# A change to a kernel

A Trainium2 kernel in raw Bass. Each change is traced through the code before it is run; then its result is given, and at the end why.

## The inputs

From the reference program:

~~~python
D_MODEL = 1024
BATCH = 1
SEQ = 256
DEPTH = 2
CHUNK = 64
PLE_DIM = 256
EPS = 1e-6
N_EVEN = (DEPTH + 1) // 2
N_ODD = DEPTH // 2
MIX_WIDTH = D_MODEL
A_HEADS = 8
A_HEAD_DIM = MIX_WIDTH // 2 // A_HEADS
A_WIDTH = A_HEADS * A_HEAD_DIM
GMLP_BLOCK = 128
B_WIDTH = MIX_WIDTH - A_WIDTH
CONV_W = 3
AB_IN = 2 * A_WIDTH + 3 * B_WIDTH
C_HEAD_DIM = 128
C_HEADS = D_MODEL // C_HEAD_DIM
C_WIDTH = C_HEADS * C_HEAD_DIM
D_FF = ((8 * D_MODEL // 3 + 127) // 128) * 128
N_EXPERTS = 8
TOP_K = 2
E_FF = 7 * D_MODEL // 2
kernel_name = "hybrid_gmlp_shortconv_hgrn2_moe_trunk"
_drawn_inputs = setup_inputs
def setup_inputs(seed: int = 0) -> dict:
    key = jax.random.key(seed)
    ks = iter(jax.random.split(key, 32))
    f32 = jnp.float32
    def nrm(shape, scale):
        return jax.random.normal(next(ks), shape, f32) * scale
    return {
        "x": nrm((BATCH, SEQ, D_MODEL), 1.0),
        "p": nrm((DEPTH, BATCH, SEQ, PLE_DIM), 1.0),
        "norm_g": 1.0 + nrm((DEPTH, 4, D_MODEL), 0.1),
        "w_in_ab": nrm((N_EVEN, D_MODEL, AB_IN), D_MODEL ** -0.5),
        "a_ln_g": 1.0 + nrm((N_EVEN, A_WIDTH), 0.1),
        "a_ln_b": nrm((N_EVEN, A_WIDTH), 0.1),
        "a_ws": nrm((N_EVEN, A_HEADS, GMLP_BLOCK, GMLP_BLOCK), GMLP_BLOCK ** -0.5),
        "a_bs": 1.0 + nrm((N_EVEN, A_HEADS, GMLP_BLOCK), 0.1),
        "b_conv": nrm((N_EVEN, CONV_W, B_WIDTH), CONV_W ** -0.5),
        "w_out_ab": nrm((N_EVEN, MIX_WIDTH, D_MODEL), MIX_WIDTH ** -0.5),
        "ffn_w_gu": nrm((N_EVEN, D_MODEL, 2 * D_FF), D_MODEL ** -0.5),
        "ffn_w_down": nrm((N_EVEN, D_FF, D_MODEL), D_FF ** -0.5),
        "w_in_c": nrm((N_ODD, D_MODEL, 4 * C_WIDTH), D_MODEL ** -0.5),
        "lb_param": nrm((DEPTH, C_WIDTH), 0.5),
        "c_onorm_g": 1.0 + nrm((N_ODD, C_WIDTH), 0.1),
        "w_out_c": nrm((N_ODD, C_WIDTH, D_MODEL), C_WIDTH ** -0.5),
        "w_router": nrm((N_ODD, D_MODEL, N_EXPERTS), D_MODEL ** -0.5),
        "b_router": nrm((N_ODD, N_EXPERTS), 0.01),
        "e_w_gu": nrm((N_ODD, N_EXPERTS, D_MODEL, 2 * E_FF), D_MODEL ** -0.5),
        "e_w_down": nrm((N_ODD, N_EXPERTS, E_FF, D_MODEL), E_FF ** -0.5),
        "ple_w_proj": nrm((DEPTH, PLE_DIM, D_MODEL), PLE_DIM ** -0.5),
        "ple_w_gate": nrm((DEPTH, D_MODEL, D_MODEL), D_MODEL ** -0.5),
    }
def setup_inputs(seed=0):
    import zlib
    import numpy as np
    out = dict(_drawn_inputs(seed))
    spreads = {}
    factors = {}
    for name, (base, spread) in spreads.items():
        noise = np.random.default_rng([zlib.crc32(name.encode()), seed]).standard_normal(out[name].shape)
        drawn = base * np.exp(spread * noise) if base else spread * noise
        out[name] = __import__('jax').numpy.asarray(drawn.astype(out[name].dtype))
    for name, factor in factors.items():
        out[name] = (out[name] * factor).astype(out[name].dtype)
    return out
~~~

## The kernel

This version passes the check below. Parts that the changes do not touch are left out, as marked.

~~~python
from contextlib import ExitStack
import concourse.bass as bass
from concourse import mybir
ALU = mybir.AluOpType
ACT = mybir.ActivationFunctionType
AXX = mybir.AxisListType.X
F32 = mybir.dt.float32
F32R = mybir.dt.float32r
BF16 = mybir.dt.bfloat16
I32 = mybir.dt.int32
U8 = mybir.dt.uint8
P = 128
# ... lines 13 to 19 left out
def trunk(nc, x_d, pT_d, columns_d, norm_g, w_in_ab, a_ln_g, a_ln_b, wsT_d, w_out_ab, ffn_w_gu,
# ... lines 21 to 23 left out
    T = SEQ // P
    KT = D // P
    HK = KT // 2
    FF = ffn_w_down.shape[1]
    FB = FF // 256
    E = e_w_down.shape[1]
    EF = e_w_down.shape[2]
    EU = EF // N
    ITEM = 6 * EU
    XTRA = T * P * 2 // (P + 1)
    ITEMS = E + XTRA
# ... lines 35 to 40 left out
    G_PLE0 = G_FFN + 3 * FB
    G_INC = G_PLE0 + 5
    G_OUTC = G_INC + 16
    G_MOE = G_OUTC + 4
    assert G_MOE % RING == 0 and ITEM % RING == 0 and G_MOE % RAW == 0
    with ExitStack() as ctx:
        def sb(name, shape, dt=F32):
            return ctx.enter_context(nc.sbuf_tensor(name, shape, dt))
        def sem(name):
            return ctx.enter_context(nc.semaphore(name))
# ... lines 51 to 63 left out
        before = sb("before", [P, P])
# ... lines 65 to 80 left out
        PS = ctx.enter_context(nc.psum_tensor("PS", [P, 8, N], F32))
# ... lines 82 to 118 left out
        acc = area(0, 2).rearrange("p (t n) -> p t n", t=T)
# ... lines 120 to 129 left out
        by_rank = spare[:, 66:66 + 2 * T].rearrange("p (k t) -> p k t", k=2)
# ... lines 131 to 134 left out
        x_full = [sem(f"x_full{t}") for t in range(T)]
        raw_full = [(sem(f"raw_full{i}a"), sem(f"raw_full{i}b")) for i in range(RING)]
        hi_done, lo_done, used = sem("hi_done"), sem("lo_done"), sem("used")
        gain_full, gain_free = sem("gain_full"), sem("gain_free")
        columns_full, router_full, ws_full, ln_full, p_full = (
            sem("columns_full"), sem("router_full"), sem("ws_full"), sem("ln_full"), sem("p_full"))
        consts, seg_in = sem("consts"), sem("seg_in")
        s_wsE, s_wr = sem("wsT_ready"), sem("wr_split")
        xT_psum, xT_act, xT_ready = sem("xT_psum"), sem("xT_act"), sem("xT_ready")
        xn_ready = sem("xn_ready")
        ss_ready, rstd_ready = sem("ss_ready"), sem("rstd_ready")
        y_squared = sem("y_squared")
        x_ready, y_half = sem("x_ready"), sem("y_half")
        v_gelu, vn_ready, xb_ready, c_ready, bg_ready, u_ready = (
            sem("v_gelu"), sem("vn_ready"), sem("xb_ready"), sem("c_ready"), sem("bg_ready"), sem("u_ready"))
        cT_psum, cT_ready, bgT_psum, yb_ready, gm_done, ya_ready = (
            sem("cT_psum"), sem("cT_ready"), sem("bgT_psum"), sem("yb_ready"), sem("gm_done"), sem("ya_ready"))
        yT_psum, ybT_ready, yb_act, ya_act, yaT_ready = sem("yT_psum"), sem("ybT_ready"), sem("yb_act"), sem("ya_act"), sem("yaT_ready")
        silu_done, h_ready, cur_step = sem("silu_done"), sem("h_ready"), sem("cur_step")
        hT_psum, hT_act, hT_ready = sem("hT_psum"), sem("hT_act"), sem("hT_ready")
        pT_act, pT_ready = sem("pT_act"), sem("pT_ready")
        gate_act = sem("gate_act")
        f_evac, q_evac, i_evac, g_evac = (
            sem("f_evac"), sem("q_evac"), sem("i_evac"), sem("g_evac"))
        fT_psum, fT_act, k_ready, qT_psum, qT_act = (
            sem("fT_psum"), sem("fT_act"), sem("k_ready"), sem("qT_psum"), sem("qT_act"))
        qk_ready, at_done = sem("qk_ready"), sem("at_done")
        o_done, o_sq, o_ready = sem("o_done"), sem("o_sq"), sem("o_ready")
        exp_ask, exp_done = sem("exp_ask"), sem("exp_done")
        lg_done, lg_max, lg_exp, sel_cnt, cnt_done, table_ready = (
            sem("lg_done"), sem("lg_max"), sem("lg_exp"), sem("sel_cnt"), sem("cnt_done"), sem("table_ready"))
        sel_ready, tsel_psum, selT_ready = sem("sel_ready"), sem("tsel_psum"), sem("selT_ready")
        gat_done, xg_act, xg_ready = sem("gathered"), sem("xg_act"), sem("xg_ready")
        ye_act, ye_ready, sc_done, acc_done = sem("ye_act"), sem("ye_ready"), sem("scattered"), sem("acc_done")
        x_stored, src_psum, src_ready, x_rows = sem("x_stored"), sem("src_psum"), sem("src_ready"), sem("x_rows")
# ... lines 170 to 175 stand in the diff
        def raw_slot(g):
            return g % RAW if g < G_MOE else g % RING
        def raw_part(g, s):
            k = raw_slot(g)
            return raw[:, k, s * HW:(s + 1) * HW] if k < RAW else more_raw[k - RAW][:, s * HW:(s + 1) * HW]
        def raw_count(g, turns):
            if g < G_MOE:
                return turns * (16 * RING // RAW) + 16 * (g // RAW + 1)
            return turns * 16 + 16 * ((g - G_MOE) // RING + 1 + (G_MOE // RAW if g % RING < RAW else 0))
        def tile_bank(t, final):
            return 4 - 3 * t if final else 4 + 2 * t
        embed_banks = ((0, 1, 2, 3), (0, 3, 6, 7))
        Y_OUT, Y_FFN, Y_PLE0, Y_OUTC, Y_MOE, Y_PLE1 = 0, 2, 5, 7, 9, 10
        ROOT = D ** -0.5
        assert ROOT == 2.0 ** -5
        def level_bank(n):
            return 4 + 2 * (n % 2)
        def x_count(stage, t, c):
            return 2 * (stage * T + t) + c + 1
        def rstd(n, t):
            return ss[:, 6 + t:7 + t] if n == 0 else lbc[:, 2, 2 * (n - 1) + t:2 * (n - 1) + t + 1]
        def y_rstd(t):
            return lbc[:, 2, 6 + t:7 + t]
        block = ctx.enter_context(nc.Block())
        @block.sync
        def _(sp):
# ... lines 202 to 227 left out
            with sp.Fori(0, (FB - 1) // 2) as it:
# ... lines 229 to 231 left out
            load_down(G_PLE0 - 1, FB - 1)
            def load_proj(layer, g, turns=0):
                load(g, ple_w_proj[layer].rearrange("(p r) n -> p (r n)", p=P), turns)
            def load_gate(layer, g, turns=0):
                for j in range(4):
                    load(g + j, ple_w_gate[4 * layer + j], turns)
# ... lines 238 to 249 left out
            def unit_gu(g, e, u, turns, first=False):
                for q in range(4):
                    if first and q == RAW:
                        sp.wait_ge(o_ready, T)
                    src = e_w_gu[bass.ds(e, 1), bass.ds(u * 4 + q, 1), :, :]
                    load(g + q, src.rearrange("e g p n -> p (e g n)"), turns, first and q < RAW)
# ... lines 256 to 259 left out
            def load_item(i, e, following):
                with sp.Fori(0, EU - 1) as u:
                    unit_gu(G_MOE + 4, e, u + 1, i * EU + u)
                    unit_down(G_MOE + 8, e, u, i * EU + u)
                if following is not None:
                    unit_gu(G_MOE + ITEM - 2, following, 0, i * EU)
# ... lines 266 to 269 left out
            unit_gu(G_MOE, 0, 0, 0, True)
# ... lines 271 to 274 left out
            last_item = sp.value_load(itab[0:1, 0:1], min_val=E - 1, max_val=ITEMS - 1)
            with sp.If(last_item > E - 1):
                with sp.Fori(E - 1, last_item) as i:
# ... lines 278 to 280 left out
            e = sp.value_load(itab[0:1, bass.ds(last_item - (E - 2), 1)], min_val=0, max_val=E - 1)
            load_item(last_item, e, None)
            load_gate(1, G_MOE + 1, last_item * EU + EU)
# ... lines 284 to 290 left out
        def _(pool):
            count = [0]
            def step(ins):
                count[0] += 1
                ins.then_inc(pool_step, 1)
                pool.wait_ge(pool_step, count[0])
# ... lines 297 to 331 left out
            last_item = pool.value_load(itab[0:1, 0:1], min_val=E - 1, max_val=ITEMS - 1)
            def write_rows(i):
                pool.wait_ge(dst_ready, i + 1)
                pool.wait_ge(y_evac, i + 1)
                pool.sem_inc(y_seen, 1)
                pool.indirect_dma_start(ybuf[:, :], bass.IndirectOffsetOnAxis(ap=dst, axis=0), yo,
                                        None).then_inc(rows_written, 16)
            with pool.Fori(0, last_item) as i:
                pool.wait_ge(src_ready, i + 1)
                pool.wait_ge(gat_done, i * 2 + 2)
                pool.sem_inc(y_seen, 1)
                pool.indirect_dma_start(xg_rows, None, xbuf[:, :], bass.IndirectOffsetOnAxis(ap=origin, axis=0)).then_inc(x_rows, 16)
                write_rows(i)
            write_rows(last_item)
            pool.wait_ge(rows_written, last_item * 16 + 16)
            pool.wait_ge(gat_done, last_item * 2 + 2)
            pool.sem_inc(y_seen, 1)
            pool.dma_start(acc, ybuf[0:SEQ, :].rearrange("(t p) n -> p t n", p=P)).then_inc(y_loaded, 16)
            pool.dma_start(xn[:, :, :], ybuf[SEQ:ROWS, :].rearrange("(t p) n -> p t n", p=P)).then_inc(y_loaded, 16)
        @block.tensor
        def _(pe):
# ... lines 353 to 358 left out
            def part(g, s, t, pair, h, first, last):
                for j in (2 * s, 2 * s + 1):
                    r = slice(j * N, (j + 1) * N)
                    tok = slice(t * P, (t + 1) * P)
                    m = split_matmul(PS[:, banks_of[pair][t], :], xT_hi[:, HK * h + j, tok], xT_lo[:, HK * h + j, tok],
                                     w_hi[:, g % RING, r], w_lo[:, g % RING, r],
                                     first and j == 0, last and j == HK - 1)
                return m
            def half_granule(g, pair, h, first, last, turns=0):
                for s in range(2):
                    pe.wait_ge(lo_done, turns * 2 * RING + (2 * g + s + 1))
                    for t in range(T):
                        m = part(g, s, t, pair, h, first, last)
                    m.then_inc(used, 1)
            def seg(g, pair, h, t, first, last, ready=None, closing=False, turns=0):
                if ready is not None:
                    pe.wait_ge(xT_ready, 2 * (ready + t) + h + 1)
                for s in range(2):
                    if t == 0:
                        pe.wait_ge(lo_done, turns * 2 * RING + (2 * g + s + 1))
                    m = part(g, s, t, pair, h, first, last)
                    if t == T - 1:
                        m.then_inc(used, 1)
                if closing and t == 0:
                    m.then_inc(y_half, 1)
            def tile_by_tile(granules, ready, turn=(), closing=False, turns=0):
                for t in range(T):
                    for g, pair, h, first, last in granules:
                        if g == granules[-1][0] and t < len(turn):
                            turn[t]()
                        seg(g, pair, h, t, first, last, ready, closing and last, turns)
# ... lines 390 to 474 left out
            def ffn_down(g, n, turns=0, first=False):
                pe.wait_ge(hT_ready, n)
                for r in range(2):
# ... lines 478 to 481 left out
                    m.then_inc(used, 1)
            def ffn_last(g, n):
                pe.wait_ge(hT_ready, n)
                pe.wait_ge(lo_done, 2 * g + 2)
                for t in range(T):
                    for c in range(2):
                        for r in range(2):
                            m = down_part(g, r, c, t, False, r == 1)
                            if t == T - 1 and c == 1:
                                m.then_inc(used, 1)
                        if not (t == T - 1 and c == 1):
                            m.then_inc(y_half, 1)
            def gu_seg(k, t):
                seg(G_FFN + k, k // 2, k % 2, t, k % 2 == 0, k % 2 == 1, T)
            for k in range(3):
                gu_seg(k, 0)
            turn_x(0, 1)
            gu_seg(3, 0)
            for k in range(3):
                gu_seg(k, 1)
            ffn_turn(1, 0)
            gu_seg(3, 1)
            ffn_down(G_FFN + 4, 1, 0, True)
            ffn_turn(2, 1)
            ffn_gu(G_FFN + 5, 2)
            ffn_down(G_FFN + 7, 2)
            ffn_turn(3, 2)
            with pe.Fori(0, (FB - 3) // 2) as it:
                for j in range(2):
                    ffn_gu(G_FFN + 8 + 3 * j, 3 + j, it)
# ... lines 512 to 518 stand in the diff
                        a_hi, a_lo = (v[:, kk * T + t, :] for v in pT_split[layer])
# ... lines 520 to 526 stand in the diff
                             xt, [lambda: turn_x(stage, 1, final)] + following, True, turns)
            pe.wait_ge(pT_ready, 1)
            proj_half(0, G_PLE0, 0)
            turn_x(1, 0)
            proj_half(0, G_PLE0, 1)
            ple_gate(G_PLE0 + 1, 1, 2 * T, [lambda: turn_x(2, 0)], False)
            def proj(n, evac=None):
                c, h = n // 2, n % 2
                if evac:
                    pe.wait_ge(*evac)
                half_granule(G_INC + n, c % 2, h, h == 0, h == 1)
            def turn_heads(src, signal):
                for hd in range(HEADS):
                    for t in range(T):
                        c = (hd % 2) * SEQ + t * P
                        m = pe.transpose(PS[:, 4 + hd // 2, c:c + P], src[:, t, hd * P:(hd + 1) * P], ident[:, :])
                    if hd % 2:
                        m.then_inc(signal, 1)
            def level(n):
                pe.wait_ge(qk_ready, n + 1)
                for hd in range(HEADS):
                    for t in range(T):
                        tok = slice(t * P, (t + 1) * P)
                        if n == 0:
                            c = (hd % 2) * SEQ + t * P
                            m = pe.matmul(PS[:, 4 + hd // 2, c:c + P], kT[:, hd, tok], qT[:, hd, tok],
# ... lines 553 to 634 left out
            pe.matmul(PS[:, 1, 2 * E:3 * E], ones[:, :], chosen[:, 1, :], start=False, stop=True,
                      skip_group_check=True).then_inc(cnt_done, 1)
            def gather(half):
                for k in range(HK * half, HK * (half + 1)):
                    for t in range(T):
                        m = pe.matmul(PS[:, 6 + half, (k % 4) * P:(k % 4 + 1) * P], xn[:, t, k * P:(k + 1) * P],
                                      sel[:, t, :], start=(t == 0), stop=(t == T - 1), skip_group_check=True)
                m.then_inc(gat_done, 1)
            def turn_sel():
                for t in range(T):
                    m = pe.transpose(PS[:, 3, t * P:(t + 1) * P], sel[:, t, :], ident[:, :])
                m.then_inc(tsel_psum, 1)
            def turn_src():
                for t in range(T):
                    m = pe.matmul(PS[:, 3, 1:2], sel[:, t, :], token[:, t:t + 1], start=(t == 0), stop=(t == T - 1),
                                  skip_group_check=True)
                m.then_inc(src_psum, 1)
            def turn_xg(n):
                pe.wait_ge(x_rows, n * 16)
                for k in range(KT):
                    m = pe.transpose(PS[:, 6 + k // HK, (k % HK) * P:(k % HK + 1) * P], xg_rows[:, k * P:(k + 1) * P], ident[:, :])
                    if k % HK == HK - 1:
                        m.then_inc(gat_done, 1)
            def turn_rows():
                pe.matmul(PS[:, 3, 0:1], ident[:, :], marks[:, 3:4], start=True, stop=False, skip_group_check=True)
                for t in range(T):
# ... lines 661 to 668 stand in the diff
                        for j in range(HK):
                            if j % 2 == 0:
                                pe.wait_ge(lo_done, turns * 2 * RING + (2 * (g + 2 * side + h) + j // 2 + 1))
                            r = slice(j * N, (j + 1) * N)
                            s = (g + 2 * side + h) % RING
                            m = split_matmul(PS[:, side, :], xT_hi[:, HK * h + j, 0:P], xT_lo[:, HK * h + j, 0:P],
                                             w_hi[:, s, r], w_lo[:, s, r], h == 0 and j == 0, h == 1 and j == HK - 1)
                            if j % 2:
                                m.then_inc(used, 1)
            def unit_turn(n):
                pe.wait_ge(h_ready, n)
                hv = hh.rearrange("p (j q r) -> p j r q", j=2, r=2)
                for j in range(2):
                    for r in range(2):
                        c = (j * 2 + r) * P
                        m = pe.transpose(PS[:, 2, c:c + P], hv[:, j, r, :], ident[:, :])
                m.then_inc(hT_psum, 1)
            def unit_down(g, n, last, turns, first=False):
                pe.wait_ge(hT_ready, n)
                for j in range(2):
                    for r in range(2):
                        pe.wait_ge(lo_done, turns * 2 * RING + (2 * (g + j) + r + 1))
                        for c in range(2):
                            a = slice((j * 2 + r) * P, (j * 2 + r + 1) * P)
                            w = slice(r * D + c * N, r * D + (c + 1) * N)
                            s = (g + j) % RING
                            m = split_matmul(PS[:, 4 + c, :], hT_hi[:, a], hT_lo[:, a],
                                             w_hi[:, s, w], w_lo[:, s, w], first and j == 0 and r == 0,
                                             last and j == 1 and r == 1)
                        m.then_inc(used, 1)
            def last_down(g, n, turns):
                pe.wait_ge(hT_ready, n)
                for j, r, c in ((0, 0, 0), (0, 0, 1), (0, 1, 0), (0, 1, 1), (1, 0, 0), (1, 1, 0), (1, 0, 1), (1, 1, 1)):
                    if c == 0:
                        pe.wait_ge(lo_done, turns * 2 * RING + (2 * (g + j) + r + 1))
                    a = slice((j * 2 + r) * P, (j * 2 + r + 1) * P)
                    w = slice(r * D + c * N, r * D + (c + 1) * N)
                    s = (g + j) % RING
                    m = split_matmul(PS[:, 4 + c, :], hT_hi[:, a], hT_lo[:, a], w_hi[:, s, w], w_lo[:, s, w],
                                     False, j == 1 and r == 1)
                    if c == 1:
                        m.then_inc(used, 1)
# ... lines 711 to 723 stand in the diff
                def unit(u):
                    unit_gu(G_MOE + 4, i * EU + u)
                    unit_down(G_MOE + 8, i * EU + u + (FB + 1), False, i * EU + u)
                    unit_turn(i * EU + u + (FB + 2))
                with pe.Fori(1, EU - 2) as u:
                    unit(u)
                if not last:
# ... lines 731 to 736 stand in the diff
                    pe.wait_ge(dst_ready, i + 2)
                    turn_rows()
                    unit_gu(G_MOE + ITEM - 2, i * EU, i * 2 + 4)
                    unit_down(G_MOE + ITEM + 2, i * EU + (FB + EU), True, i * EU)
            warm(6)
            pe.wait_ge(xn_ready, T)
            pe.wait_ge(sel_ready, 1)
            gather(0)
            gather(1)
            pe.wait_ge(cur_step, 1)
            turn_rows()
            warm(5)
            unit_gu(G_MOE, 0, 2)
            pe.wait_ge(table_ready, 1)
            last_item = pe.value_load(itab[0:1, 0:1], min_val=E - 1, max_val=ITEMS - 1)
            with pe.Fori(0, last_item) as i:
                item(i, False)
            item(last_item, True)
            for t, c in ((0, 0), (0, 1), (1, 0), (1, 1)):
                if t == 0:
                    pe.wait_ge(ye_ready, c + 1)
                o, q = PS[:, (4, 1)[t] + c, :], slice(HK * c, HK * (c + 1))
# ... lines 759 to 767 stand in the diff
                    if t == 0 and j == 2:
                        turn_x(4, 1, True)
                    seg(G_MOE + 1 + j, OUT_FINAL + j // 2, j % 2, t, j % 2 == 0, j % 2 == 1, 6 * T, j % 2 == 1,
                        last_item * EU + EU)
        @block.scalar
        def _(act):
            def hi(g, turns=0):
                for s in range(2):
                    part = slice(s * HW, (s + 1) * HW)
                    if g >= RING:
                        act.wait_ge(used, turns * 2 * RING + (2 * (g - RING) + s + 1))
                    act.wait_ge(raw_full[raw_slot(g)][s], raw_count(g, turns))
                    act.activation(w_hi[:, g % RING, part], raw_part(g, s), ACT.Copy).then_inc(hi_done, 1)
            def product(g, turns=0):
                act.wait_ge(used, turns * 2 * RING + 2 * g)
            def his(a, b):
                for g in range(a, b):
                    hi(g)
            def xT_half(t, n, v, b, final=False):
                act.wait_ge(xT_psum, 2 * T * n + 2 * t + b + 1)
                for j in range(HK):
                    kt, src = HK * b + j, PS[:, tile_bank(t, final) + b, j * P:(j + 1) * P]
                    m = act.activation(xT_hi[:, kt, t * P:(t + 1) * P], src, ACT.Copy,
                                       scale=1.0 if v is None else vcol[:, v + kt:v + kt + 1])
                m.then_inc(xT_act, 1)
            def xT(t, n, v, final=False):
                for b in range(2):
                    xT_half(t, n, v, b, final)
            def square_y(t, c, src):
                act.activation(junk[:, t * D + c * N:t * D + (c + 1) * N], src, ACT.Square, scale=ROOT,
# ... lines 798 to 800 left out
            def square_x(t):
                act.activation(junk[:, t * D:(t + 1) * D], x[:, t, :], ACT.Square, scale=ROOT,
                               accum_out=ss[:, 4 + t:5 + t]).then_inc(ss_ready, 1)
            def by_tile(dst, src, func, n, signal):
                act.wait_ge(rstd_ready, T * n + T)
                for t in range(T):
                    m = act.activation(dst[:, t, :], src[:, t, :], func, scale=rstd(n, t))
# ... lines 808 to 818 left out
            act.activation(wr_hi, wr[:, :, :], ACT.Copy).then_inc(s_wr, 1)
# ... lines 820 to 822 left out
            product(G_AB + 2)
            by_tile(av, PS[:, 0:2, :], ACT.Gelu_apprx_tanh, 0, v_gelu)
            his(7, 9)
            product(G_AB + 4)
            by_tile(xb, PS[:, 2:4, :], ACT.Copy, 0, xb_ready)
            his(9, 12)
            product(G_AB + 8)
            by_tile(bg, PS[:, 6:8, :], ACT.Copy, 0, bg_ready)
            act.wait_ge(cT_psum, 1)
            act.activation(cT[:, :, 2:SEQ + 2], PS[:, 2:4, :].rearrange("p b (k s) -> p (b k) s", k=2),
                           ACT.Copy).then_inc(cT_ready, 1)
            his(12, 14)
            product(G_AB + 10)
            act.wait_ge(ybT_ready, 1)
            act.activation(xT_hi[:, HK:KT, :], ybT, ACT.Copy).then_inc(yb_act, 1)
            by_tile(uu, PS[:, 0:2, :], ACT.Gelu_apprx_tanh, 0, u_ready)
            act.wait_ge(yT_psum, 1)
            act.activation(xT_hi[:, 0:HK, :], PS[:, 0:2, :].rearrange("p b (k s) -> p (b k) s", k=2),
                           ACT.Copy).then_inc(ya_act, 1)
# ... lines 842 to 847 left out
            for c in range(2):
                product(G_OUT + 3 + c)
# ... lines 850 to 854 left out
            def silu(b):
                for t in range(T):
                    m = act.activation(sg[:, t * 256:(t + 1) * 256], PS[:, 2 * (b % 2) + t, 0:256], ACT.Silu,
                                       scale=rstd(1, t))
                m.then_inc(silu_done, 1)
            def hT(n, b):
                act.wait_ge(hT_psum, n)
                act.activation(hT_hi[:, :], PS[:, b, :], ACT.Copy).then_inc(hT_act, 1)
            product(G_FFN + 2)
# ... lines 864 to 867 left out
            product(G_FFN + 4)
# ... lines 869 to 873 left out
            product(G_FFN + 7)
# ... lines 875 to 877 left out
            with act.Fori(0, (FB - 3) // 2) as it:
                for j in range(2):
                    hi(27 + 3 * j, it)
                    hi(28 + 3 * j, it)
                    product(G_FFN + 10 + 3 * j, it)
# ... lines 883 to 885 left out
            def pT(n):
                act.wait_ge(p_full, 16 * n)
                act.activation(pT_split[n - 1][0], pT_in.rearrange("p (k c) -> p k c", c=P), ACT.Copy).then_inc(pT_act, 1)
            def gate(t, c, final=False):
                act.activation(embeds[1 if final else 0][:, t, c, :], PS[:, tile_bank(t, final) + c, :], ACT.Sigmoid).then_inc(gate_act, 1)
            product(G_PLE0 - 2)
            pT(1)
# ... lines 893 to 897 left out
            product(G_PLE0)
# ... lines 899 to 901 left out
            product(G_PLE0 + 1)
            xT(1, 2, None)
            his(52, 54)
            for t in range(T):
                if t:
                    his(54, 56)
                for c in range(2):
                    if t == 0:
                        act.wait_ge(y_half, Y_PLE0 + c + 1)
                    else:
                        product(G_PLE0 + 3 + 2 * c)
# ... lines 913 to 917 left out
            product(G_INC + 2)
            by_tile(f_nat[:, :, 0:N], PS[:, 0:2, :], ACT.Copy, 2, f_evac)
            his(59, 61)
            product(G_INC + 4)
            by_tile(f_nat[:, :, N:D], PS[:, 2:4, :], ACT.Copy, 2, f_evac)
            his(61, 62)
            product(G_INC + 6)
            by_tile(q_nat[:, :, 0:N], PS[:, 0:2, :], ACT.Copy, 2, q_evac)
# ... lines 926 to 930 left out
            product(G_INC + 8)
            by_tile(q_nat[:, :, N:D], PS[:, 2:4, :], ACT.Copy, 2, q_evac)
# ... lines 933 to 937 left out
            product(G_INC + 10)
            by_tile(iv[:, :, 0:N], PS[:, 0:2, :], ACT.Copy, 2, i_evac)
            his(66, 68)
            product(G_INC + 12)
            by_tile(iv[:, :, N:D], PS[:, 2:4, :], ACT.Copy, 2, i_evac)
            his(68, 70)
            product(G_INC + 14)
# ... lines 945 to 947 left out
            product(G_INC + 16)
# ... lines 949 to 955 left out
            def scale_x(t):
                act.wait_ge(rstd_ready, 3 * T + t + 1)
                act.activation(xn[:, t, :], x[:, t, :], ACT.Copy, scale=rstd(3, t)).then_inc(xn_ready, 1)
# ... lines 959 to 965 left out
            for c in range(2):
                product(G_OUTC + 2 + 2 * c)
# ... lines 968 to 977 left out
            def xg(n):
                for b in range(2):
                    act.wait_ge(gat_done, n * 2 + (b - 1))
                    for j in range(HK):
                        k = HK * b + j
                        m = act.activation(xT_hi[:, k, 0:P], PS[:, 6 + b, j * P:(j + 1) * P], ACT.Copy,
                                           scale=vcol[:, V_N12 + k:V_N12 + k + 1])
                    m.then_inc(xg_act, 1)
            def unit_silu():
                act.activation(sg, PS[:, 0, :], ACT.Silu).then_inc(silu_done, 1)
            act.activation(sg[:, 0:1], ones[:, 0:1], ACT.Silu)
            xg(1)
            hi(77)
            def output(g, turns):
                product(g, turns)
                act.activation(yo, PS[:, 4:6, :].rearrange("p b n -> p (b n)"), ACT.Copy).then_inc(y_evac, 1)
            def item(i, last):
                product(G_MOE + 2, i * EU)
                unit_silu()
                hi(G_MOE + 7, i * EU)
                output(G_MOE + 4, i * EU)
                hT(i * EU + (FB + 1), 2)
                hi(G_MOE + 8, i * EU)
                hi(G_MOE + 9, i * EU)
                if last:
                    act.wait_ge(tsel_psum, 1)
                    act.activation(selT[:, :, :], PS[:, 3, 0:T * P].rearrange("p (t c) -> p t c", t=T),
                                   ACT.Copy).then_inc(selT_ready, 1)
                def unit(u, end):
                    for q in (10, 11, 12):
# ... lines 1008 to 1013 stand in the diff
                    hi(G_MOE + 13, i * EU + u)
                    hi(G_MOE + 14, i * EU + u)
                    hT(i * EU + u + (FB + 2), 2)
# ... lines 1017 to 1030 stand in the diff
                item(i, False)
            item(last_item, True)
            ended = last_item * EU + EU
            for c in range(2):
                if c == 0:
                    act.wait_ge(y_half, Y_MOE + 1)
                else:
                    product(G_MOE, ended)
                act.activation(ye_hi[:, HK * c:HK * (c + 1), :],
                               PS[:, 4 + c, :].rearrange("p (k c) -> p k c", k=HK), ACT.Copy).then_inc(ye_act, 1)
            def square_acc(t):
                for c in range(2):
                    act.wait_ge(acc_done, T + 2 * t + c + 1)
                    square_y(t, c, acc[:, t, c * N:(c + 1) * N])
            square_acc(0)
            hi(G_MOE + 4, ended)
            xT_half(0, 6, None, 0, True)
            product(G_MOE + 1, ended)
            xT_half(0, 6, None, 1, True)
            square_acc(1)
            for c in range(2):
                act.wait_ge(y_half, Y_PLE1 + c + 1)
                gate(0, c, True)
                if c == 0:
                    xT(1, 6, None, True)
            for c in range(2):
                product(G_MOE + 3 + 2 * c, ended)
                gate(1, c, True)
        @block.vector
        def _(dve):
# ... lines 1061 to 1066 left out
            def step(ins):
                emit(ins)
                settle()
# ... lines 1070 to 1094 left out
            def norm_x(n, t):
# ... lines 1096 to 1098 left out
                dve.sem_inc(rstd_ready, 1)
            def weigh_y(t, c, gains, src):
# ... lines 1101 to 1103 left out
                if t == T - 1 and c == 1 and gains < 5:
                    settle()
                    dve.sem_inc(gain_free, 1)
# ... lines 1107 to 1118 left out
            def xT_half(t, n, v, b, final=False):
                dve.wait_ge(xT_act, 2 * T * n + 2 * t + b + 1)
                for j in range(HK):
                    kt, src = HK * b + j, PS[:, tile_bank(t, final) + b, j * P:(j + 1) * P]
                    dst, up = xT_lo[:, kt, t * P:(t + 1) * P], xT_hi[:, kt, t * P:(t + 1) * P].bitcast(F32)
                    if v is None:
# ... lines 1125 to 1146 left out
            dve.sem_inc(exp_ask, 1)
# ... lines 1148 to 1185 left out
            dve.wait_ge(used, 2 * (G_AB + 6))
# ... lines 1187 to 1214 left out
            dve.sem_inc(ybT_ready, 1)
# ... lines 1216 to 1238 left out
            for c in range(2):
                dve.wait_ge(used, 2 * (G_OUT + 3 + c))
# ... lines 1241 to 1247 left out
            def hidden(n, b):
                dve.wait_ge(silu_done, n)
# ... lines 1250 to 1267 left out
            with dve.Fori(0, (FB - 3) // 2) as it:
# ... lines 1269 to 1274 left out
            def pT(n):
                dve.wait_ge(pT_act, n)
                up, low = pT_split[n - 1]
                dve.tensor_tensor(low, pT_in.rearrange("p (k c) -> p k c", c=P), up.bitcast(F32),
                                  ALU.subtract).then_inc(pT_ready, 1)
# ... lines 1280 to 1287 left out
            pT(1)
# ... lines 1289 to 1295 left out
            dve.wait_ge(used, 2 * G_PLE0)
# ... lines 1297 to 1318 left out
            dve.sem_inc(qk_ready, 1)
# ... lines 1320 to 1338 left out
            dve.sem_inc(qk_ready, 1)
            lo(64)
            for lv in range(1, 8):
# ... lines 1342 to 1350 left out
                dve.sem_inc(qk_ready, 1)
# ... lines 1352 to 1358 left out
            dve.sem_inc(qk_ready, 1)
            dve.wait_ge(g_evac, 2)
            dve.wait_ge(gain_full, 48)
            for t in range(T):
                step(dve.tensor_tensor(gg[:, t, :], gg[:, t, :], gain[:, :], ALU.mult))
                if t == T - 1:
                    dve.sem_inc(gain_free, 1)
# ... lines 1366 to 1387 left out
            for c in range(2):
                dve.wait_ge(used, 2 * (G_OUTC + 2 + 2 * c))
# ... lines 1390 to 1423 left out
            dve.sem_inc(lg_max, 1)
# ... lines 1425 to 1432 left out
            dve.sem_inc(sel_cnt, 1)
# ... lines 1434 to 1480 left out
            which = rt[:, 192:192 + XTRA * E].rearrange("p (j e) -> p j e", j=XTRA)
            named = rt[:, 192 + XTRA * E:192 + 2 * XTRA * E].rearrange("p (j e) -> p j e", j=XTRA)
            moved = rt[:, 128:128 + XTRA * T * E].rearrange("p (j t e) -> p j t e", j=XTRA, t=T)
            every = [P, XTRA, T, E]
            step(dve.tensor_tensor(pair, later, by_col(over), ALU.mult))
            emit(dve.tensor_reduce(place, pair, AXX, ALU.add))
            step(dve.tensor_reduce(head[:, 0:1], over, AXX, ALU.add))
            emit(dve.tensor_scalar(head[:, 0:1], head[:, 0:1], float(E - 1), None, ALU.add))
            emit(dve.memset(head[:, 1:2], float(E - 1)))
            step(dve.tensor_tensor(which, place.unsqueeze(1).broadcast_to([P, XTRA, E]),
                                   iota_c[:, 0:XTRA].unsqueeze(2).broadcast_to([P, XTRA, E]), ALU.is_equal))
            step(dve.tensor_tensor(which, which, over.unsqueeze(1).broadcast_to([P, XTRA, E]), ALU.mult))
            emit(dve.tensor_tensor(named, which, iota_c[:, 0:E].unsqueeze(1).broadcast_to([P, XTRA, E]), ALU.mult))
            further = row[:, :, E + 1:E + 1 + XTRA]
            for v, extra in ((slot.rearrange(tE, t=T), tab[:, 0, :, E + 1:E + 1 + XTRA]),
                             (gates.rearrange(tE, t=T), tab[:, 1, :, E + 1:E + 1 + XTRA]), (rows, further)):
                step(dve.tensor_tensor(moved, v.unsqueeze(1).broadcast_to(every),
                                       which.unsqueeze(2).broadcast_to(every), ALU.mult))
                step(dve.tensor_reduce(extra.rearrange("p t j -> p j t"), moved, AXX, ALU.add))
            emit(dve.tensor_scalar(further, further, float(P), None, ALU.add))
            emit(dve.tensor_reduce(head[:, 2:2 + XTRA], named, AXX, ALU.add))
            step(dve.tensor_scalar(tab[:, 0, :, E + 1:E + 1 + XTRA], tab[:, 0, :, E + 1:E + 1 + XTRA], -float(P), None, ALU.add))
            dve.tensor_copy(itab[0:1, 0:2 + XTRA], head[0:1, :]).then_inc(table_ready, 1)
            dve.wait_ge(table_ready, 1)
            last_item = dve.value_load(itab[0:1, 0:1], min_val=E - 1, max_val=ITEMS - 1)
            lo(77)
# ... lines 1507 to 1513 stand in the diff
                step(dve.tensor_tensor(part_gate, gates, rank, ALU.mult))
# ... lines 1515 to 1523 stand in the diff
            def item(i, last):
                unit_hidden(i * EU + (FB + 1))
                lo(G_MOE + 7, i * EU)
                hT(i * EU + (FB + 1), 2)
                if not last:
                    dve.wait_ge(src_psum, i + 1)
                    dve.tensor_copy(origin, PS[:, 3, 1:2]).then_inc(src_ready, 1)
                lo(G_MOE + 8, i * EU)
                lo(G_MOE + 9, i * EU)
                def unit(u, end):
# ... lines 1534 to 1539 stand in the diff
                        dve.wait_ge(rows_written, i * 16 + 16)
                        dve.tensor_copy(dst, PS[:, 3, 0:1]).then_inc(dst_ready, 1)
                    lo(G_MOE + 13, i * EU + u)
# ... lines 1543 to 1558 stand in the diff
                dve.wait_ge(cur_step, i + 2)
                compare()
                item(i, False)
            item(last_item, True)
            for c in range(2):
                dve.wait_ge(ye_act, c + 1)
                dve.tensor_tensor(ye_lo[:, HK * c:HK * (c + 1), :], PS[:, 4 + c, :].rearrange("p (k c) -> p k c", k=HK),
                                  ye_hi[:, HK * c:HK * (c + 1), :].bitcast(F32), ALU.subtract).then_inc(ye_ready, 1)
            def add_acc(t):
                for c in range(2):
                    dve.wait_ge(sc_done, 2 * t + c + 1)
                    part = acc[:, t, c * N:(c + 1) * N]
                    dve.scalar_tensor_tensor(out=part, in0=PS[:, (4, 1)[t] + c, :], scalar=cur[:, 0, t:t + 1], in1=part,
                                             op0=ALU.mult, op1=ALU.add).then_inc(acc_done, 1)
            def weigh_acc(t):
                for c in range(2):
                    dve.wait_ge(acc_done, T + 2 * t + c + 1)
                    weigh_y(t, c, 5, acc[:, t, c * N:(c + 1) * N])
            add_acc(0)
            weigh_acc(0)
            stats_y(3, 0)
            add_y(4, 0)
            add_acc(1)
            xT(0, 6, None, True)
            weigh_acc(1)
            stats_y(3, 1)
            add_y(4, 1)
            lo(G_MOE + 4, last_item * EU + EU)
# ... lines 1587 to 1593 left out
_LAID_OUT = ["x", "pT", "columns", "norm_g", "w_in_ab", "a_ln_g", "a_ln_b", "a_wsT", "w_out_ab", "ffn_w_gu",
             "ffn_w_down", "w_in_c", "c_onorm_g", "w_out_c", "w_router", "b_router", "e_w_gu", "e_w_down",
             "ple_w_proj", "ple_w_gate"]
def granules(w, sides=1, columns=512):
    n, rows, m = w.shape
    w = w.reshape(n, 2, 4, P, sides, m // sides // columns, columns)
    w = w.transpose(0, 5, 1, 3, 2, 4, 6)
    return w.reshape(n, 2 * m // sides // columns, P, 4 * sides * columns)
# ... lines 1602 to 1606 left out
def kernel(**inputs):
# ... lines 1608 to 1619 left out
    data["pT"] = data["p"][:, 0].reshape(2, -1, P, 2).transpose(0, 2, 3, 1).reshape(2, P, -1)
# ... lines 1621 to 1631 left out
~~~

## The check

Each version is built for the chip and then run in the instruction-level simulator with its race detector on. The run must end, and the outputs must be finite and agree with the reference within bounds. A version can fail by a data race, a semaphore race, a deadlock, NaN or inf, wrong values, a read of memory that it has not written, or a refusal by the build. The simulator fills memory that was never written with NaN and refuses most reads of bytes that still belong to an earlier tile.

## Change 1, to the kernel above

~~~diff
--- before.py
+++ after.py
@@ -170,6 +170,7 @@
         rows_zero, rows_psum, dst_ready, y_evac, rows_written, y_loaded, y_seen = (
             sem("rows_zero"), sem("rows_psum"), sem("dst_ready"), sem("y_evac"), sem("rows_written"), sem("y_loaded"),
             sem("y_seen"))
+        rank_ready, acc_scaled = sem("rank_ready"), sem("acc_scaled")
         dve_step, pool_step = sem("dve_step"), sem("pool_step")
         stored = sem("stored")
         more_raw = [area(k, 2) for k in (2, 5, 7)]
@@ -512,7 +513,7 @@
                     ffn_down(G_FFN + 10 + 3 * j, 2 * it + (j + 3), it)
                     ffn_turn(2 * it + (j + 4), 3 + j)
             ffn_last(G_PLE0 - 1, FB)
-            def proj_half(layer, g, kk, turns=0):
+            def proj_half(layer, g, kk, turns=0, counts=(1, 1)):
                 pe.wait_ge(lo_done, turns * 2 * RING + (2 * g + kk + 1))
                 for c in range(2):
                     for t in range(T):
@@ -520,7 +521,8 @@
                         w = slice(kk * D + c * N, kk * D + (c + 1) * N)
                         m = split_matmul(PS[:, embed_banks[layer][2 * c + t], :], a_hi, a_lo,
                                          w_hi[:, g % RING, w], w_lo[:, g % RING, w], kk == 0, kk == 1)
-                m.then_inc(used, 1)
+                if counts[kk]:
+                    m.then_inc(used, counts[kk])
             def ple_gate(g, stage, xt, following, final, turns=0):
                 pair = OUT_FINAL if final else OUT
                 tile_by_tile([(g + j, pair + j // 2, j % 2, j % 2 == 0, j % 2 == 1) for j in range(4)],
@@ -661,8 +663,8 @@
                     m = pe.matmul(PS[:, 3, 0:1], sel[:, t, :], cur[:, 1, t:t + 1], start=False, stop=(t == T - 1),
                                   skip_group_check=True)
                 m.then_inc(rows_psum, 1)
-            def unit_gu(g, turns, tokens=None):
-                for side in range(2):
+            def unit_gu(g, turns, tokens=None, sides=(0, 1)):
+                for side in sides:
                     for h in range(2):
                         if tokens is not None and side == 0:
                             pe.wait_ge(xg_ready, tokens + (h - 1))
@@ -711,13 +713,15 @@
                     elif j == 1 and r == 1:
                         m.then_inc(y_half, 1)
             def item(i, last):
+                pe.wait_ge(silu_done, i * EU + (FB + 1))
+                unit_gu(G_MOE + 4, i * EU, None, (0,))
                 unit_turn(i * EU + (FB + 1))
                 if last:
                     turn_sel()
                 else:
                     pe.wait_ge(sel_ready, i + 2)
                     turn_src()
-                unit_gu(G_MOE + 4, i * EU)
+                unit_gu(G_MOE + 4, i * EU, None, (1,))
                 pe.wait_ge(y_evac, i + 1)
                 unit_down(G_MOE + 8, i * EU + (FB + 1), False, i * EU, True)
                 unit_turn(i * EU + (FB + 2))
@@ -731,6 +735,8 @@
                     turn_xg(i + 1)
                 unit(EU - 2)
                 if last:
+                    pe.wait_ge(pT_ready, 2)
+                    proj_half(1, G_MOE, 0, i * EU + EU, (0, 2))
                     pe.wait_ge(selT_ready, 1)
                     last_down(G_MOE + ITEM - 2, i * EU + (FB + EU), i * EU)
                 else:
@@ -759,9 +765,7 @@
                 pe.matmul(o, selT[:, t, :], ye_hi[:, q, :], start=True, stop=False, skip_group_check=True)
                 pe.matmul(o, selT[:, t, :], ye_lo[:, q, :], start=False, stop=True,
                           skip_group_check=True).then_inc(sc_done, 1)
-            pe.wait_ge(pT_ready, 2)
-            for kk in range(2):
-                proj_half(1, G_MOE, kk, last_item * EU + EU)
+            proj_half(1, G_MOE, 1, last_item * EU + EU, (0, 2))
             turn_x(4, 0, True)
             for t in range(T):
                 for j in range(4):
@@ -1008,6 +1012,8 @@
                         hi(G_MOE + q, i * EU + u)
                     product(G_MOE + 8, i * EU + u)
                     unit_silu()
+                    if last and end is None:
+                        pT(2)
                     if end:
                         xg(i + 2)
                         act.wait_ge(rows_written, i * 16 + 16)
@@ -1017,14 +1023,16 @@
                     hi(G_MOE + 15, i * EU + u)
                 with act.Fori(0, EU - 2) as u:
                     unit(u, False)
-                unit(EU - 2, not last)
                 if last:
-                    pT(2)
-                else:
+                    act.wait_ge(rank_ready, 1)
+                    act.wait_ge(y_loaded, 32)
+                    for t in range(T):
+                        act.activation(acc[:, t, :], acc[:, t, :], ACT.Copy, scale=by_rank[:, 0, t:t + 1]).then_inc(acc_scaled, 1)
+                unit(EU - 2, None if last else True)
+                if not last:
                     for q in (4, 5, 6):
                         hi(G_MOE + ITEM + q, i * EU)
             hi(G_MOE + 6)
-            product(G_MOE + 4)
             act.wait_ge(table_ready, 1)
             last_item = act.value_load(itab[0:1, 0:1], min_val=E - 1, max_val=ITEMS - 1)
             with act.Fori(0, last_item) as i:
@@ -1507,7 +1515,7 @@
             def unit_hidden(n):
                 dve.wait_ge(silu_done, n)
                 dve.tensor_tensor(hh, sg, PS[:, 1, :], ALU.mult).then_inc(h_ready, 1)
-            def add_rows():
+            def rank_gates():
                 dve.wait_ge(rows_psum, last_item + 1)
                 dve.wait_ge(dst_ready, last_item + 1)
                 emit(dve.tensor_copy(cur[:, 0, :].unsqueeze(2), tab[:, 1, :, bass.ds(last_item + 1, 1)]))
@@ -1515,9 +1523,10 @@
                 step(dve.tensor_reduce(by_rank[:, 1, :], part_gate.rearrange(tE, t=T), AXX, ALU.add))
                 step(dve.tensor_tensor(part_gate, gates, part_gate, ALU.subtract))
                 step(dve.tensor_reduce(by_rank[:, 0, :], part_gate.rearrange(tE, t=T), AXX, ALU.add))
-                dve.wait_ge(y_loaded, 32)
+                dve.sem_inc(rank_ready, 1)
+            def add_rows():
                 for t in range(T):
-                    step(dve.tensor_scalar(acc[:, t, :], acc[:, t, :], by_rank[:, 0, t:t + 1], None, ALU.mult))
+                    dve.wait_ge(acc_scaled, t + 1)
                     dve.scalar_tensor_tensor(out=acc[:, t, :], in0=xn[:, t, :], scalar=by_rank[:, 1, t:t + 1],
                                              in1=acc[:, t, :], op0=ALU.mult, op1=ALU.add).then_inc(acc_done, 1)
                 dve.wait_ge(acc_done, T)
@@ -1534,6 +1543,8 @@
                     for q in (10, 11, 12):
                         lo(G_MOE + q, i * EU + u)
                     unit_hidden(i * EU + u + (FB + 2))
+                    if last and end is None:
+                        pT(2)
                     if end:
                         xg(i + 2)
                         dve.wait_ge(rows_psum, i + 1)
@@ -1543,16 +1554,18 @@
                     lo(G_MOE + 14, i * EU + u)
                     hT(i * EU + u + (FB + 2), 2)
                     lo(G_MOE + 15, i * EU + u)
+                if last:
+                    rank_gates()
                 with dve.Fori(0, EU - 2) as u:
                     unit(u, False)
-                unit(EU - 2, not last)
                 if last:
-                    pT(2)
                     add_rows()
-                else:
+                unit(EU - 2, None if last else True)
+                if not last:
                     for q in (4, 5, 6):
                         lo(G_MOE + ITEM + q, i * EU)
             lo(G_MOE + 6)
+            dve.wait_ge(used, 2 * (G_MOE + 4))
             with dve.Fori(0, last_item) as i:
                 dve.wait_ge(rows_psum, i + 1)
                 select(i + 2)
~~~

### Trace

1. Hunks in order.
 - New semaphores `rank_ready`, `acc_scaled`.
 - `proj_half` gains `counts`, the amount added to `used` per half.
 - `unit_gu` gains `sides`.
 - PE `item`: wait on `silu_done`, side 0 of the second unit (bank 0) moved ahead of `unit_turn`, side 1 (bank 1) left after the sel/src work.
 - PE last item: `pT_ready` wait and `proj_half(1, G_MOE, 0, ...)` before `last_down`; the second half stays after the scatter.
 - ACT: `pT(2)` moved into the last unit; `acc` scaled in place on ACT before that unit; `product(G_MOE+4)` removed.
 - DVE: `add_rows` split into `rank_gates` and the adds, both moved earlier; `pT(2)` moved; a `used` wait added before the loop.

2. Constants. D_FF = 2816, so FB = 11. EF = 3584 gives EU = 7 and ITEM = 42. Each turn adds `2 * RING` to the counts and a unit has 6 granules, so RING = 6. The code's `hi(77)` just before the loop agrees with G_MOE = 78. Granules relative to G_MOE: gu0 is 0..3, gu1 4..7, down0 8..9, gu2 10..13, and so on to gu6 34..37, down5 38..39. A non-last item then runs the next gu0 at 40..43 and down6 at 44..45; the last item runs down6 at 40..41 and the projection at 42.

3. Does removing `product(G_MOE + 4)` expose bank 1? For item 0, ACT now waits only `product(G_MOE + 2, 0)`, so granules 0 and 1 (side 0, bank 0) are finished; `unit_silu` reads only bank 0. DVE's `unit_hidden` reads bank 1, which needs granules 2 and 3. The new `dve.wait_ge(used, 2 * (G_MOE + 4))` stands before the loop and covers them. For item i >= 1 the next gu0 has relative granules -2..1, so `product(G_MOE + 2, i * EU)` covers both sides, and DVE inherits that through `silu_done`. Later units wait `product(G_MOE + 8, ...)`, which covers granules 4..7. Bank 1 is guarded in all three cases.

4. Can that DVE wait hang? It follows `lo(G_MOE + 6)`; PE's `unit_gu(G_MOE, 0, 2)` needs `lo_done` only for granules 0..3 and `xg_ready`, both earlier on DVE. It is met.

5. PE side 0 moved ahead. Writing bank 0 for gu1 needs silu of unit 0 finished. The count is `i * EU + (FB + 1)`: 12 for item 0, 19 for item 1, the same number `unit_hidden` uses. ACT's first silu of an item depends on gu0 only, so nothing circles. Granules 4 and 5 were converted before the loop (item 0) or by `for q in (4, 5, 6)` at the previous item's end. Granule 7 is converted after `unit_hidden`, and PE needs it only for side 1. Side 1 writes bank 1 after `unit_turn` has waited `h_ready`, which follows DVE's read of bank 1.

6. Order of `used`: side 0 adds for 4 and 5, side 1 for 6 and 7, then the down. The sequence of granules is unchanged, so each threshold still names the same granules. `output(G_MOE + 4, i * EU)` needs only what precedes granule 4, and `pe.wait_ge(y_evac, i + 1)` still precedes `unit_down`. The next silu overwrites `sg` only after granule 7, which PE issues after `h_ready`. That region is also ordered.

7. First projection half. It writes banks (0, 3, 6, 7) before `last_down`. Bank 0: last read by the silu of gu6. PE has just run `unit_turn(i * EU + 18)`, waiting for `h_ready` of that unit, which follows `silu_done`. Bank 3: `turn_sel` data is read by ACT's `selT` copy, yet `pe.wait_ge(selT_ready, 1)` comes after the projection. Is that a collision? ACT issues the copy before the units' silus; the Trainium skill's PSUM page calls the ScalarE queue strict FIFO, so the later silu's increment follows the copy, and `pT_act` to `pT_ready` gives a second path. DVE's reads of bank 3 belong to earlier items, covered by `dst_ready`. Banks 6 and 7: the last readers are the `xg` copies for this item, covered by `xg_ready` before its gu0; a last item runs no `turn_xg`.

8. Are the partial sums kept until the second half? Between the halves PE runs `last_down` (banks 4, 5) and the scatter ((4, 1)[t] + c, so 4, 5, 1, 2). None touches 0, 3, 6 or 7, so neither data nor `has_written` bits there are cleared. The second half starts with `kk == 0` false and accumulates. No hole there.

9. Projection counts. The first half adds 0, the second 2. `last_down`'s four increments therefore still bring `used` to the value for granule 42, and `product(G_MOE, ended)`, which guards reading bank 5, is not met early. `product(G_MOE + 1, ended)` is met by the 2. `hi(G_MOE + 4, ended)` waits for granule 40 in slot 4, freed by `last_down`. Layer 0 keeps (1, 1). The first half's weight is q = 12 of the last unit, converted by `lo` before `unit_hidden`.

10. Deadlock in the last unit. ACT: q 10..12, `product(G_MOE + 8)`, silu, `pT(2)`. DVE: the matching `lo`, hidden, `pT(2)`. PE: gu6, down5, `unit_turn`, then `pT_ready`. Neither `pT` waits on PE work after `unit_turn`. ACT's `hi(G_MOE + 15)` needs granule 39 (down5), already before `unit_turn`. Then `hT` and `last_down` proceed. The load behind `p_full` 32 is on unprinted lines; if it sat behind the gate loads, those need at most raw slots freed by granule 40, converted before `pT`.

11. `pT_split[1]` is defined on left-out lines, so an alias with `hh`, `sg` or `hT` cannot be excluded from print. The same holds for `by_rank` in `spare` and for `part_gate`, now written before the units.

12. `rank_gates` waits `rows_psum` and `dst_ready` at `last_item + 1`. `turn_rows` runs once before and once in each of `last_item` items, so the count is reached; its read of `cur[:, 1, ...]` is over and only `cur[:, 0, :]` is rewritten. The closing `step` settles before `sem_inc(rank_ready, 1)`.

13. ACT scaling: waits `rank_ready` and `y_loaded` 32, the sum of both DMAs. Pool reaches them after `y_evac` of `last_item + 1`, issued early in this item by `output`. The operand is a [P, 1] fp32 scale with Copy, legal for ScalarE, in place over the same elements. DVE waits `acc_scaled` t + 1 before adding, and inherits `y_loaded` for `xn`. `acc_done` still reaches T before `add_acc`. ACT needs nothing from DVE beyond `rank_ready` before the unit, so no cycle forms.

14. Weighing: every printed order closes. The riskiest new access is the early projection write into banks 0 and 3, closed by `h_ready` in `unit_turn` and by ACT's queue order through `pT_ready`. The residue is unseen aliasing of `pT_split[1]`, `by_rank` and `part_gate`. The forecast is a pass.

Verdict before the run: it passes the check (chance of passing: 82 in 100).

### Result

The version passed the check. It also gave the right result on a Trainium2 chip.

## Why change 1 passed

A near version failed with a data race:

~~~text
PsumBankConflict: PSUM bank conflict (core 0): Activation READ(PS) and the earlier PE WRITE(PS) both use PSUM bank 5, partitions 0-31, and nothing orders them: the earlier instruction is PE instruction #6572 and engine Activation is only synchronized with PE instructions through #6569.
Prior Instruction I-4303 :  PE Matmult out=[dt.float32@PS_set+2560:[[4096, 128], [1, 512]]] in=[dt.float32r@w_lo_set+11776:[[12288, 128], [1, 512]], dt.float32r@hT_hi_set+384:[[512, 128], [1, 128]]] start_tensor_calc=False stop_tensor_calc=True tile_size=(128, 128) tile_position=(0, 0)  update:S[used]++1
[cut]
~~~

From that version to this one:

~~~diff
--- before.py
+++ after.py
@@ -514,5 +514,5 @@
                     ffn_turn(2 * it + (j + 4), 3 + j)
             ffn_last(G_PLE0 - 1, FB)
-            def proj_half(layer, g, kk, turns=0):
+            def proj_half(layer, g, kk, turns=0, counts=(1, 1)):
                 pe.wait_ge(lo_done, turns * 2 * RING + (2 * g + kk + 1))
                 for c in range(2):
@@ -522,5 +522,6 @@
                         m = split_matmul(PS[:, embed_banks[layer][2 * c + t], :], a_hi, a_lo,
                                          w_hi[:, g % RING, w], w_lo[:, g % RING, w], kk == 0, kk == 1)
-                m.then_inc(used, 1)
+                if counts[kk]:
+                    m.then_inc(used, counts[kk])
             def ple_gate(g, stage, xt, following, final, turns=0):
                 pair = OUT_FINAL if final else OUT
@@ -736,5 +737,5 @@
                 if last:
                     pe.wait_ge(pT_ready, 2)
-                    proj_half(1, G_MOE, 0, i * EU + EU)
+                    proj_half(1, G_MOE, 0, i * EU + EU, (0, 2))
                     pe.wait_ge(selT_ready, 1)
                     last_down(G_MOE + ITEM - 2, i * EU + (FB + EU), i * EU)
@@ -765,5 +766,5 @@
                 pe.matmul(o, selT[:, t, :], ye_lo[:, q, :], start=False, stop=True,
                           skip_group_check=True).then_inc(sc_done, 1)
-            proj_half(1, G_MOE, 1, last_item * EU + EU)
+            proj_half(1, G_MOE, 1, last_item * EU + EU, (0, 2))
             turn_x(4, 0, True)
             for t in range(T):
~~~

`used` is one running count that PE raises in issue order, and `product(G_MOE, ended)` takes its value as proof that `last_down` has left bank 5. The change puts `proj_half(1, G_MOE, 0, ...)` ahead of `last_down`, so the easiest break is an increment counted out of granule order. `if counts[kk]:` with `(0, 2)` prevents it: the early half adds nothing, the four `last_down` increments reach the threshold, and the second half adds both of its own afterwards.

The near version kept `m.then_inc(used, 1)` in the early half. The threshold was then met after the third `last_down` increment, that of (1, 0, 1), while (1, 1, 1) was still to finish. The message shows this: a PE write at PS offset 2560, which is bank 5, with `hT_hi` offset 384 = (1*2+1)*128, slot 5 of `w_lo` and `stop_tensor_calc=True`. PE instruction #6572 is unordered, Activation being synchronized only through #6569. The Activation read is likely the `ye_hi` copy of `PS[:, 4 + c, :]` at c = 1; its instruction is cut off.

The deciding rule is the code's count. The Trainium skill's PSUM page adds that two engines on one bank and quadrant collide. The near version on a chip: not run.

The trace in hindsight. Step 9 decided it: it saw that the early half adds 0, so `product(G_MOE, ended)` is not met early, which is exactly what the near version broke.

Step 2 is false: "agrees with G_MOE = 78". ACT runs `hi(77)` and next `hi(G_MOE + 6)`, so G_MOE is 72; `G_MOE` is `G_FFN` + 58, giving `G_FFN` 14, and `product(G_FFN + 10 + 3 * j, it)` is 24 after `hi(27 + 3 * j, it)` at the first trip. The later steps use relative granules, so nothing else moves.

Step 11 left the aliasing of `pT_split[1]`, `by_rank` and `part_gate` to lines left out, and step 10 guessed at the load behind `p_full`. The simulator's pass closes both for the checker, and the right result on a chip agrees.

To carry over. When work that increments a shared progress counter moves ahead of other work counted by it, recount each wait on that counter, and keep the early part's increments back until the granules before it have been counted.
